# A change to a kernel

A Trainium2 kernel in raw Bass for eight cores. Each change is traced through the code before it is run; then its result is given, and at the end why.

## The inputs

From the reference program:

~~~python
D_MODEL = 1024
BATCH = 8
SEQ = 2048
DEPTH = 1
DEC_BATCH = 128
DEC_SEQ = 8
PAST_LEN = 16384
MIX_WIDTH = D_MODEL
A_HEADS = 4
A_HEAD_DIM = MIX_WIDTH // 2 // A_HEADS
A_WIDTH = A_HEADS * A_HEAD_DIM
B_HEADS = 4
B_HEAD_DIM = MIX_WIDTH // 2 // B_HEADS
B_WIDTH = B_HEADS * B_HEAD_DIM
IN_COLS = 4 * A_WIDTH + 4 * B_WIDTH
D_FF = ((-(-8 * D_MODEL // 3)) + 255) // 256 * 256
PLE_DIM = 256
CHUNK = 32
ROPE_BASE = 10000.0
NORM_EPS = 1e-5
DN_ALPHA = (2.0 * DEPTH) ** 0.25
DN_BETA = (8.0 * DEPTH) ** -0.25
def setup_inputs(seed: int = 0) -> dict:
    key = jax.random.key(seed)
    ks = jax.random.split(key, 24)
    nrm = lambda k, shape, scale: jax.random.normal(k, shape, jnp.float32) * scale
    return {
        "x_prompt": nrm(ks[0], (BATCH, SEQ, D_MODEL), 1.0),
        "x_sample": nrm(ks[1], (DEC_BATCH, DEC_SEQ, D_MODEL), 1.0),
        "p_prompt": nrm(ks[2], (DEPTH, BATCH, SEQ, PLE_DIM), 1.0),
        "p_sample": nrm(ks[3], (DEPTH, DEC_BATCH, DEC_SEQ, PLE_DIM), 1.0),
        "state_hgrn": nrm(ks[4], (DEPTH, DEC_BATCH, A_HEADS, A_HEAD_DIM, A_HEAD_DIM), 0.5),
        "state_ret": nrm(ks[5], (DEPTH, DEC_BATCH, B_HEADS, B_HEAD_DIM, B_HEAD_DIM), 0.5),
        "lb_logits": nrm(ks[6], (DEPTH + 1, A_WIDTH), 0.1),
        "w_in": nrm(ks[7], (DEPTH, D_MODEL, IN_COLS), D_MODEL ** -0.5),
        "a_norm_g": 1.0 + nrm(ks[8], (DEPTH, A_WIDTH), 0.01),
        "b_norm_g": 1.0 + nrm(ks[9], (DEPTH, B_WIDTH), 0.01),
        "b_norm_b": nrm(ks[10], (DEPTH, B_WIDTH), 0.01),
        "w_out": nrm(ks[11], (DEPTH, MIX_WIDTH, D_MODEL), DN_BETA * MIX_WIDTH ** -0.5),
        "ln1_g": 1.0 + nrm(ks[12], (DEPTH, D_MODEL), 0.01),
        "ln1_b": nrm(ks[13], (DEPTH, D_MODEL), 0.01),
        "w_ffn_gate": nrm(ks[14], (DEPTH, D_MODEL, D_FF), D_MODEL ** -0.5),
        "w_ffn_up": nrm(ks[15], (DEPTH, D_MODEL, D_FF), D_MODEL ** -0.5),
        "w_ffn_down": nrm(ks[16], (DEPTH, D_FF, D_MODEL), DN_BETA * D_FF ** -0.5),
        "ln2_g": 1.0 + nrm(ks[17], (DEPTH, D_MODEL), 0.01),
        "ln2_b": nrm(ks[18], (DEPTH, D_MODEL), 0.01),
        "w_ple_proj": nrm(ks[19], (DEPTH, PLE_DIM, D_MODEL), PLE_DIM ** -0.5),
        "w_ple_gate": nrm(ks[20], (DEPTH, D_MODEL, D_MODEL), D_MODEL ** -0.5),
        "b_ple_gate": nrm(ks[21], (DEPTH, D_MODEL), 0.01),
    }
~~~

## The kernel

This version passes the check below. Parts that the changes do not touch are left out, as marked.

~~~python
import collections
import contextlib
import math
import numpy as np
import concourse.bass as bass
import concourse.mybir as mybir
from concourse.bass_utils import run_bass_kernel_spmd
F32 = mybir.dt.float32
BF16 = mybir.dt.bfloat16
AF = mybir.ActivationFunctionType
ALU = mybir.AluOpType
NCORES = 8
D = 1024
DFF = 2816
NT = 17
NTOK = NT * 128
# ... lines 17 to 59 left out
SEMS = (
    "d_tab d_stg0 d_stg1 d_stg2 d_si0 d_si1 d_so0 d_so1 d_cs d_css d_kt0 d_kt1 d_kts d_nsp "
    "init0 init lbd oml consts cast_pool "
    "pe_pr ea ed pe_kv kvd pe_sc scd pe_o nrm pe_ms rln rs pe_ctr ob sq mix sbfA sbfB sta stb "
    "ln scan ex en qd kd sw rt rot lns scans exs els qs ks0 ktes kds s0b vm nrms "
# ... lines 65 to 71 stand in the diff
BTILES = [[0, 1, 2, 3], [4, 5, 6, 7], [8, 9, 10, 11], [12, 13, 14], [15, 16]]
NB = len(BTILES)
BTOK = [(b[0] * 128, len(b) * 128) for b in BTILES]
def n_chunks(G):
    return CHUNKS[G]
def weight_loads():
# ... lines 78 to 84 stand in the diff
    out += [(("wo", k), "pool") for k in range(8)]
    for G in range(NG):
        for part in ("wg", "wu"):
            out += [((part, G, kk), "pool") for kk in range(0, 8, 2)]
# ... lines 89 to 94 left out
LOAD_NO = {name: n for n, (name, _) in enumerate(LOADS)}
MIXER_LOADS = 50
SLOT, USES, BEFORE = [], [], []
for _n in range(len(LOADS)):
    _sl = _n % 2 if _n < MIXER_LOADS else (_n - MIXER_LOADS) % 3
    BEFORE.append(max([_k for _k in range(_n) if SLOT[_k] == _sl], default=None))
# ... lines 101 to 107 left out
def build():
# ... lines 109 to 130 left out
    def src_of(name):
        if name[0] == "x":
            return xT_d[name[1], name[2]], (2, 512)
        if name[0] == "w":
            _, p, grp, kk = name
# ... lines 136 to 153 left out
    with top:
        s = {n: top.enter_context(nc.semaphore(n)) for n in SEMS}
        def sbt(stack, name, shape, dt=F32):
            return stack.enter_context(nc.sbuf_tensor(name, list(shape), dt))
        ps = [top.enter_context(nc.psum_tensor("psb%d" % i, [128, 512], F32)) for i in range(8)]
        hT = sbt(top, "hT", [128, 8, NTOK], BF16)
# ... lines 160 to 164 left out
        def stage_in(e, name):
# ... lines 166 to 169 left out
            src = src_of(name)[0]
            dst = stage_view(name) if name[0] in ("wg", "wu", "wd") else stage[SLOT[n]][:, 0:math.prod(src.shape[1:])]
            e.dma_start(out=dst, in_=src).then_inc(s["d_stg%d" % SLOT[n]], 16)
        def stage_out(e, name, dst, factor=None):
            n = LOAD_NO[name]
            e.wait_ge(s["d_stg%d" % SLOT[n]], 16 * USES[n])
            if CAST_COUNT[name][0] == "act":
                e.activation(out=dst, in_=stage_view(name), func=AF.Copy).then_inc(s["cast_act"], 1)
            elif factor is not None:
                e.tensor_scalar(out=dst, in0=stage_view(name), scalar1=float(factor), scalar2=None, op0=ALU.mult).then_inc(
                    s["cast_" + CAST_COUNT[name][0]], 1)
            else:
                e.tensor_copy(out=dst, in_=stage_view(name)).then_inc(s["cast_" + CAST_COUNT[name][0]], 1)
# ... lines 183 to 185 left out
        phase_mixer(nc, s, ps, locals_of(
            hT=hT, stage=stage, sbt=sbt, tab_d=tab_d, sa_d=sa_d, sb_d=sb_d, nsa_s=nsa_s, nsb_s=nsb_s, nsa_p=nsa_p, nsb_p=nsb_p,
            cs_d=cs_d, css_d=css_d, stage_in=stage_in, stage_out=stage_out, wait_cast=wait_cast))
        phase_ffn(nc, s, ps, locals_of(
            hT=hT, stage=stage, sbt=sbt, x_ap=x_ap, y_ap=y_ap, pT_d=pT_d, ln1g=ln1g,
            ln1b=ln1b, ln2g=ln2g, ln2b=ln2b, bpg=bpg, stage_in=stage_in, stage_out=stage_out, wait_cast=wait_cast))
    return nc
# ... lines 193 to 229 stand in the diff
    return {w: n for n, w in enumerate(names)}
KVN = number(("kv", "skv"))
SCN = number(("sc", "ssc", "inter"))
ON = number(("o", "sintra", "smu"))
MSN = number(("ms", "sms"))
PN, EV = {}, {}
_na, _nd = 0, 0
for _j in range(8):
    for _u in range(16):
        _g = GROUPS[pass_of(_j)][_u // 4]
        _todo = [(_j, _g, _u % 4)] + ([(_j, _g, "s")] if _j in SAMPLE_IT and _u % 4 == 3 else [])
# ... lines 241 to 250 left out
def phase_mixer(nc, s, ps, g):
    hT, stage = g.hT, g.stage
    a1 = contextlib.ExitStack()
    with a1:
# ... lines 255 to 258 left out
        TH = g.sbt(a1, "TH", [128, 4, 512]); SQ = g.sbt(a1, "SQ", [128, 4, 512])
        LF = g.sbt(a1, "LF", [128, 2, 512]); EB = g.sbt(a1, "EB", [128, 2, 512])
        SG = g.sbt(a1, "SG", [128, 4, 512])
        qT = g.sbt(a1, "qT", [128, 4, 512], BF16); kT = g.sbt(a1, "kT", [128, 4, 512], BF16)
        ktok = g.sbt(a1, "ktok", [128, 4, 4, 128], BF16)
        V = [g.sbt(a1, "v%d" % i, [128, 4, 512], BF16) for i in range(2)]
# ... lines 265 to 267 left out
        ob = [g.sbt(a1, "ob%d" % i, [128, 512]) for i in range(2)]
        rs = [g.sbt(a1, "rs%d" % i, [128, 512]) for i in range(2)]
        smask = g.sbt(a1, "smask", [128, 512], BF16)
        epsb = g.sbt(a1, "epsb", [128, 544], BF16)
        onesb = g.sbt(a1, "onesb", [128, 128], BF16)
        elast = g.sbt(a1, "elast", [128, 2, 4, 4]); elS = g.sbt(a1, "elS", [128, 4, 16])
        ca = g.sbt(a1, "ca", [128, 20])
# ... lines 275 to 280 stand in the diff
            return tab[:, o:o + w]
        def hs(h):
            return slice(h * 128, (h + 1) * 128)
        def h4(ap):
            return ap.rearrange("p (h t) -> p h t", h=4)
# ... lines 286 to 288 left out
        S0 = {"A": [wq[:, i * 2048:(i + 1) * 2048].bitcast(F32) for i in range(2)],
              "B": [thf[:, i * 1024:(i + 1) * 1024] for i in range(2)]}
        S0b = {"A": wq[:, 4096:5120], "B": sqf[:, 0:512].bitcast(BF16)}
        vm = {"A": wq[:, 5120:6144].rearrange("p (j c) -> p j c", j=2),
              "B": sqf[:, 512:1024].bitcast(BF16).rearrange("p (j c) -> p j c", j=2)}
        kdS = {"A": h4(wq[:, 6144:6656]), "B": h4(EB[:, 1, 0:256].bitcast(BF16))}
        kteS = {"A": h4(wq[:, 6656:7168]), "B": h4(EB[:, 1, 256:512].bitcast(BF16))}
# ... lines 296 to 299 left out
        csS = oS[:, 0:256].rearrange("p (a t) -> p a t", a=2)
        def s0v(p, i):
            return S0[p][i % 2].rearrange("p (j h v) -> p j h v", j=2, h=4)
        def s0bv(p):
            return S0b[p].rearrange("p (j h v) -> p j h v", j=2, h=4)
        def wgt(j, grp):
# ... lines 306 to 311 stand in the diff
            return float(GAM[h] ** n)
        def sp(e):
            e.dma_start(out=tab[:], in_=g.tab_d).then_inc(s["d_tab"], 16)
            def s0_load(p, i):
                if i >= 2:
                    e.wait_ge(s["d_so%d" % (i % 2)], 16 * ((4 if p == "B" else 0) + i // 2))
                src = g.sa_d if p == "A" else g.sb_d
                e.dma_start(out=S0[p][i % 2], in_=src[i]).then_inc(s["d_si%d" % (i % 2)], 16)
            def s0_store(p, i):
                e.wait_ge(s["kvd"], KVN["skv", p, i, 1] + 1)
                dst = g.nsa_s if p == "A" else g.nsb_s
                e.dma_start(out=dst[i], in_=S0[p][i % 2]).then_inc(s["d_so%d" % (i % 2)], 16)
# ... lines 324 to 342 left out
            e.wait_ge(s["mix"], MSN["sms", "A"] + 1)
# ... lines 344 to 362 left out
        def pe(e):
            def product(p):
                j, grp, idx = p
                n = PN[p]
                bank = ps[n % 3]
# ... lines 368 to 377 left out
                t0 = (j % 4) * 512
                if grp == "v":
                    t0 = 2048 if idx == "s" else t0 + idx * 128
# ... lines 381 to 390 left out
            def kv(w):
# ... lines 392 to 394 left out
                sem, cnt = EV[j, "v", c]
# ... lines 396 to 401 left out
            def sc(w):
# ... lines 403 to 412 left out
            def out(w):
                _, j, h = w
                if ON[w] >= 2:
                    e.wait_ge(s["nrm"], ON[w] - 1)
                e.wait_ge(s["scd"], SCN["sc", j, h] + 1)
                e.wait_ge(s["sbf" + pass_of(j)], 4 * (j % 4) + 3)
                bank = o_bank(w)
                for c in range(4):
                    one = b_first(j, c)
                    r = e.matmul(bank[:, hs(c)], lhsT=V[j % 2][:, c, hs(h)], rhs=scm[:, h, hs(c)], start=(c == 0),
                                 stop=one, skip_group_check=True)
                    if not one:
                        r = e.matmul(bank[:, hs(c)], lhsT=Sbf[:, (4 * j + c) % 5, hs(h)], rhs=qT[:, h, hs(c)], start=False, stop=True,
                                     skip_group_check=True)
                r.then_inc(s["pe_o"], 1)
            def center(w):
# ... lines 429 to 435 stand in the diff
                p = w[1] if w[0] == "sms" else pass_of(w[1])
# ... lines 437 to 443 stand in the diff
                        for h in range(4):
                            r = e.matmul(ps[7][:, hs(h)].rearrange("p (j t) -> p j t", t=8), lhsT=onesb[:],
                                         rhs=epsb[:, 512 + 8 * h:520 + 8 * h][:, None, :].to_broadcast([128, 16, 8]),
                                         start=False, stop=True, skip_group_check=True)
                    else:
                        r = e.matmul(h4(ps[7][:]), lhsT=onesb[:], rhs=epsb[:, hs(w[2])][:, None, :].to_broadcast([128, 4, 128]),
                                     start=False, stop=True, skip_group_check=True)
                r.then_inc(s["pe_ms"], 1)
            def sample_scores(w):
                p = w[1]
                if p == "A":
# ... lines 455 to 461 left out
            def sample_intra(w):
                p = w[1]
                if ON[w] >= 2:
                    e.wait_ge(s["nrm"], ON[w] - 1)
                e.wait_ge(s["scd"], SCN["ssc", p] + 1)
                bank = o_bank(w)
# ... lines 468 to 470 left out
            def sample_inter(w):
                _, p, i = w
                e.wait_ge(s["s0b"], 8 * (p == "B") + i + 1)
# ... lines 474 to 480 left out
            def sample_kv(w):
                _, p, i, q = w
                if i == 0:
                    e.wait_ge(s["d_kts"], 16 * (1 + (p == "B")))
# ... lines 485 to 497 left out
            for it in range(9):
                for u in range(16):
                    if it < 8:
                        grp = GROUPS[pass_of(it)][u // 4]
# ... lines 502 to 525 left out
        def act(e):
            def prod_wait(p):
                e.wait_ge(s["pe_pr"], PN[p] + 1)
            def tanh_f(j, idx):
                prod_wait((j, "f", idx))
                if idx == "s":
                    dst = ob[0][:]
                else:
                    dst = TH[:, idx, :]
                    if j:
                        e.wait_ge(s["kd"], 4 * (j - 1) + idx + 1)
                e.activation(out=dst, in_=ps[PN[j, "f", idx] % 3][:], func=AF.Tanh, scale=0.5).then_inc(s["ea"], 1)
            def silu_q(j, idx):
                prod_wait((j, "q", idx))
                if idx == "s":
                    dst = ob[1][:]
                else:
                    dst = SQ[:, idx, :]
                    if j:
                        e.wait_ge(s["qd"], 4 * (j - 1) + idx + 1)
                e.activation(out=dst, in_=ps[PN[j, "q", idx] % 3][:], func=AF.Silu).then_inc(s["ea"], 1)
            def silu_g(j, idx):
                prod_wait((j, "g", idx))
                if idx == "s":
                    if j == 4:
# ... lines 551 to 559 stand in the diff
                e.wait_ge(s["ea"], EV[j, "f", h][1])
                if n >= 2:
                    e.wait_ge(s["kd"], n - 1)
                e.activation(out=LF[:, n % 2, :], in_=TH[:, h, :], func=AF.Ln, scale=aH[:, h:h + 1], bias=aB[:, h:h + 1]).then_inc(s["ln"], 1)
            def exps(j, h):
                n = 4 * j + h
                e.wait_ge(s["scan"], n + 1)
                if n >= 2:
                    e.wait_ge(s["qd"], n - 1)
                e.activation(out=EB[:, n % 2, :], in_=LF[:, n % 2, :], func=AF.Exp).then_inc(s["ex"], 1)
                e.wait_ge(s["ex"], n + 1)
                e.activation(out=LF[:, n % 2, :], in_=LF[:, n % 2, :], func=AF.Exp, scale=-1.0).then_inc(s["en"], 1)
            def ln_s():
                e.wait_ge(s["ea"], EV[0, "f", "s"][1])
                for h in range(4):
                    r = e.activation(out=rs[1][:, hs(h)], in_=ob[0][:, hs(h)], func=AF.Ln, scale=aH[:, h:h + 1], bias=aB[:, h:h + 1])
                r.then_inc(s["lns"], 1)
            def exps_s():
                e.wait_ge(s["scans"], 1)
                e.activation(out=oS[:], in_=rs[1][:], func=AF.Exp).then_inc(s["exs"], 1)
                e.wait_ge(s["exs"], 1)
                e.activation(out=rs[1][:], in_=rs[1][:], func=AF.Exp, scale=-1.0).then_inc(s["exs"], 1)
            def swap(j, grp, idx):
# ... lines 583 to 589 left out
                bank = ps[PN[p] % 3]
                e.activation(out=sw[n % 2][0:64, :], in_=bank[64:128, :], func=AF.Copy)
                e.activation(out=sw[n % 2][64:128, :], in_=bank[0:64, :], func=AF.Copy).then_inc(s["sw"], 1)
            def turn_keys(j, pr):
                if j < 4:
                    e.wait_ge(s["kd"], 4 * j + 2 * pr + 2)
                else:
                    e.wait_ge(s["rot"], ROT[j, "k", 2 * pr + 1] + 1)
                if j:
                    e.wait_ge(s["pe_kv"], KVN["kv", j - 1, 3] + 1)
                e.dma_start_transpose(out=ktok[:, 2 * pr:2 * pr + 2].rearrange("p h c k -> p (h c) k"),
                                      in_=kT[:, 2 * pr:2 * pr + 2, :].rearrange("p h t -> p (h t)")).then_inc(s["d_kt%d" % pr], 16)
            def turn_sample(p):
                e.wait_ge(s["ktes"], 1 + (p == "B"))
                if p == "B":
                    e.wait_ge(s["pe_kv"], KVN["skv", "A", 7, 1] + 1)
                e.dma_start_transpose(out=kS[:], in_=kteS[p].rearrange("p h t -> p (h t)")).then_inc(s["d_kts"], 16)
            def state_copy(j, c):
# ... lines 608 to 610 left out
                e.wait_ge(s["kvd"], KVN["kv", j, c] + 1)
                e.wait_ge(s["pe_o"], ON["o", j - 1, 3] + 1)
                for h in range(4):
# ... lines 614 to 622 stand in the diff
                    else:
                        e.wait_ge(s["nrm"], ON["smu", "B"] + 1)
                    src = oS[:]
                else:
                    _, j, h = w
                    if pass_of(j) == "A":
                        e.wait_ge(s["pe_o"], ON["o", j, h] + 1)
# ... lines 630 to 680 stand in the diff
                        if u in (5, 6):
                            out_copy(j, u - 5)
                        if u in (6, 7):
                            square(("ms", j, u - 6))
                        if u in (8, 9):
                            if it == 7 and u == 8:
                                root(("sms", "B"))
                            root(("ms", j, u - 8))
                        if u in (10, 11):
                            out_copy(j, u - 8)
                        if u in (11, 12):
                            square(("ms", j, u - 9))
# ... lines 693 to 722 stand in the diff
                            swap(4, "kq"[u // 4 - 1], "s")
                        if u in (8, 10):
# ... lines 725 to 734 stand in the diff
                e.wait_ge(s["pe_pr"], PN[p] + 1)
            def v_evict(j, idx):
                prod_wait((j, "v", idx))
                bank = ps[PN[j, "v", idx] % 3]
                if idx == "s":
                    if j == 4:
                        e.wait_ge(s["vm"], 16)
                        e.wait_ge(s["pe_o"], ON["sintra", "A"] + 1)
                    dst = vS[:]
                else:
                    if j >= 2:
                        e.wait_ge(s["pe_o"], ON["o", j - 2, 3] + 1)
                    dst = V[j % 2][:, idx, :]
                if j < 4:
                    e.tensor_copy(out=dst, in_=bank[:]).then_inc(s["ed"], 1)
                else:
                    vs = tc("vss" if idx == "s" else "vs")
                    e.tensor_tensor(out=h4(dst), in0=h4(bank[:]), in1=vs[:, :, None].to_broadcast([128, 4, 128]),
                                    op=ALU.mult).then_inc(s["ed"], 1)
            def chain(w):
# ... lines 755 to 761 left out
                if n:
                    jp, cp = divmod(n - 1, 4)
                    e.wait_ge(s["kvd"], KVN["kv", jp, cp] + 1)
                for h in range(4):
                    if b_first(j, c):
                        r = e.tensor_copy(out=Z[:, h, :], in_=ps[6][:, hs(h)])
                    else:
                        sc = elast[:, jp % 2, h, cp:cp + 1] if j < 4 else gdec(h, 128)
                        r = e.scalar_tensor_tensor(out=Z[:, h, :], in0=Z[:, h, :], scalar=sc, in1=ps[6][:, hs(h)], op0=ALU.mult, op1=ALU.add)
                r.then_inc(s["kvd"], 1)
                if j < 4 and n != 15:
                    e.wait_ge(s["kvd"], KVN[w] + 1)
                    if j:
                        e.wait_ge(s["pe_o"], ON["o", j - 1, 3] + 1)
# ... lines 776 to 803 left out
                e.tensor_copy(out=oS[:], in_=o_bank(w)[:]).then_inc(s["nrm"], 1)
            def sample_add(w):
# ... lines 806 to 808 left out
                dst = h4(oS[:])[:, :, 16 * i:16 * i + 16]
# ... lines 810 to 828 left out
                e.tensor_tensor(out=oS[:], in0=oS[:], in1=o_bank(w)[:], op=ALU.subtract).then_inc(s["nrm"], 1)
# ... lines 830 to 834 left out
            def qk(j, h):
                n = 4 * j + h
                e.wait_ge(s["ex"], n + 1)
                e.wait_ge(s["ea"], EV[j, "q", h][1])
                if j:
                    e.wait_ge(s["pe_o"], ON["o", j - 1, h] + 1)
                e.tensor_copy(out=elast[:, j % 2, h, :], in_=EB[:, n % 2, 127:512:128])
                e.scalar_tensor_tensor(out=qT[:, h, :], in0=SQ[:, h, :], scalar=aN[:, h:h + 1], in1=EB[:, n % 2, :],
                                       op0=ALU.mult, op1=ALU.mult).then_inc(s["qd"], 1)
                e.wait_ge(s["en"], n + 1)
                if j:
                    e.wait_ge(s["d_kt%d" % (h // 2)], 16 * j)
                e.scalar_tensor_tensor(out=kT[:, h, :], in0=TH[:, h, :], scalar=1.0, in1=LF[:, n % 2, :],
                                       op0=ALU.subtract, op1=ALU.mult).then_inc(s["kd"], 1)
            def scan_s():
                e.wait_ge(s["lns"], 1)
                e.tensor_tensor_scan(out=rs[1][:], data0=rs[0][:], data1=rs[1][:], initial=0.0, op0=ALU.mult, op1=ALU.add).then_inc(s["scans"], 1)
            def qk_s():
                e.wait_ge(s["exs"], 1)
                e.wait_ge(s["ea"], EV[0, "q", "s"][1])
                e.tensor_copy(out=elS[:].rearrange("p h j -> p (h j)"), in_=oS[:, 7:512:8]).then_inc(s["els"], 1)
                e.tensor_tensor(out=qS[:].rearrange("p h t -> p (h t)"), in0=ob[1][:], in1=oS[:], op=ALU.mult).then_inc(s["qs"], 1)
                e.wait_ge(s["exs"], 2)
                e.scalar_tensor_tensor(out=ob[0][:], in0=ob[0][:], scalar=1.0, in1=rs[1][:], op0=ALU.subtract, op1=ALU.mult).then_inc(s["ks0"], 1)
                e.wait_ge(s["ks0"], 1)
                for h in range(4):
                    r = e.tensor_scalar(out=rs[1][:, hs(h)], in0=ob[0][:, hs(h)], scalar1=aN[:, h:h + 1], scalar2=None, op0=ALU.mult)
                r.then_inc(s["ks0"], 1)
                e.wait_ge(s["ks0"], 2)
                e.wait_ge(s["els"], 1)
                e.tensor_tensor(out=kteS["A"].rearrange("p h (j t) -> p (h j) t", t=8), in0=rs[1][:].rearrange("p (n t) -> p n t", t=8),
                                in1=elS[:].rearrange("p h j -> p (h j)")[:, :, None].to_broadcast([128, 64, 8]), op=ALU.mult).then_inc(s["ktes"], 1)
                e.tensor_copy(out=kdS["A"].rearrange("p h t -> p (h t)"), in_=rs[1][:]).then_inc(s["kds"], 1)
            def rotate(j, grp, idx):
# ... lines 869 to 871 left out
                bank = ps[PN[p] % 3]
# ... lines 873 to 883 left out
                e.tensor_tensor(out=view(T0), in0=view(bank[:]), in1=cos, op=ALU.mult).then_inc(s["ed"], 1)
                e.tensor_tensor(out=view(sw[n % 2]), in0=view(sw[n % 2]), in1=sin, op=ALU.mult).then_inc(s["rt"], 1)
                if idx == "s":
                    dst = (qS if grp == "q" else kdS["B"]).rearrange("p h t -> p (h t)")
                    if grp == "q":
                        e.wait_ge(s["pe_sc"], SCN["inter", "A", 7] + 1)
                else:
                    dst = (qT if grp == "q" else kT)[:, idx, :]
                    if grp == "q":
                        e.wait_ge(s["pe_o"], ON["o", j - 1, idx] + 1)
                    else:
                        e.wait_ge(s["pe_sc"], SCN["sc", j - 1, idx] + 1)
                        e.wait_ge(s["d_kt%d" % (idx // 2)], 16 * j)
                e.wait_ge(s["ed"], EV[p][1]); e.wait_ge(s["rt"], n + 1)
                e.tensor_tensor(out=dst, in0=T0, in1=sw[n % 2], op=ALU.add).then_inc(s["rot"], 1)
                if idx == "s" and grp == "k":
                    e.wait_ge(s["rot"], n + 1)
# ... lines 901 to 938 stand in the diff
            e.tensor_tensor(out=oml, in0=tc("l0"), in1=tc("l1"), op=ALU.subtract).then_inc(s["lbd"], 1)
            e.wait_ge(s["oml"], 1)
            e.tensor_scalar(out=aH, in0=oml, scalar1=0.5, scalar2=None, op0=ALU.mult).then_inc(s["consts"], 1)
            e.tensor_scalar(out=aB, in0=oml, scalar1=-0.5, scalar2=1.0, op0=ALU.mult, op1=ALU.add).then_inc(s["consts"], 1)
            e.tensor_scalar(out=aN, in0=oml, scalar1=-0.5, scalar2=None, op0=ALU.mult).then_inc(s["consts"], 1)
            e.wait_ge(s["consts"], 3)
            e.wait_ge(s["init"], 3)
# ... lines 946 to 954 stand in the diff
                        if it == 4 and u == 3:
                            v_evict(4, "s")
                    for w in slot_work(it, u):
                        if w[0] == "kv":
                            chain(w)
                        elif w[0] == "sc":
                            mask(w)
                        elif w[0] == "ssc":
                            sample_mask(w)
                        elif w[0] == "sintra":
                            sample_first(w)
                        elif w[0] == "inter":
                            sample_add(w)
                        elif w[0] == "skv":
# ... lines 969 to 1006 stand in the diff
                        if it == 4 and u in (8, 12):
                            rotate(4, "kq"[u // 4 - 2], "s")
        def pool(e):
            e.memset(smask[:], 1.0).then_inc(s["init0"], 1)
            e.memset(rs[0][:], 1.0).then_inc(s["init0"], 1)
            e.memset(epsc, EPS).then_inc(s["init0"], 1)
            e.wait_ge(s["init0"], 3)
            e.memset(smask[:, 0:512:128], 0.0).then_inc(s["init"], 1)
            e.memset(rs[0][:, 0:512:8], 0.0).then_inc(s["init"], 1)
            e.memset(onesb[:], 1.0).then_inc(s["init"], 1)
            def dst_of(name):
# ... lines 1018 to 1023 left out
                _, p, grp, kk = name
                return (wA if p == "A" else wB)[:, GROUPS[p].index(grp), 2 * kk:2 * kk + 2, :]
            def sample_in(p, i):
                n = 8 * (p == "B") + i
                e.wait_ge(s["d_si%d" % (i % 2)], 16 * (4 * (p == "B") + i // 2 + 1))
                if i:
                    e.wait_ge(s["pe_sc"], SCN["inter", p, i - 1] + 1)
                e.tensor_copy(out=S0b[p], in_=S0[p][i % 2]).then_inc(s["s0b"], 1)
                sem, cnt = EV[0 if p == "A" else 4, "v", "s"]
                e.wait_ge(s[sem], cnt)
                if i:
                    e.wait_ge(s["pe_kv"], KVN["skv", p, i - 1, 1] + 1)
                for jj in range(2):
                    e.tensor_scalar(out=vm[p][:, jj, :], in0=vS[:], scalar1=tc("ind")[:, 2 * i + jj:2 * i + jj + 1], scalar2=None,
                                    op0=ALU.mult).then_inc(s["vm"], 1)
# ... lines 1039 to 1059 left out
def phase_ffn(nc, s, ps, g):
    hT = g.hT
    st_ = contextlib.ExitStack()
    with st_:
# ... lines 1064 to 1086 left out
        def hs(h):
            return slice(h * 128, (h + 1) * 128)
# ... lines 1089 to 1159 left out
        def pe(e):
# ... lines 1161 to 1170 left out
            def gate_up(G, b, c):
                m = CH[G, b, c]
                t0, n = BTOK[b]
# ... lines 1174 to 1184 left out
                bank = u_bank(G, m)
# ... lines 1186 to 1258 left out
        def act(e):
# ... lines 1260 to 1265 left out
            def turn(n):
# ... lines 1267 to 1269 left out
                dst = hT[:, :, hs(n)] if n < NT else h2T[:]
# ... lines 1271 to 1311 left out
        def dve(e):
# ... lines 1313 to 1332 left out
            def norm(n):
                p, t = n % 2, n % NT
                if n == 0:
                    e.wait_ge(s["gsc"], 1); e.wait_ge(s["bsc"], 1)
                if n == NT:
                    e.wait_ge(s["d_gbc"], 32); e.wait_ge(s["d_bbc"], 32)
                e.scalar_tensor_tensor(out=R[:, t, :], in0=R[:, t, :], scalar=mv2[p][:, 0:1], in1=g_bc[:],
                                       op0=ALU.subtract, op1=ALU.mult).then_inc(s["lnc"], 1)
                e.wait_ge(s["rs2"], n + 1); e.wait_ge(s["lnc"], n + 1)
                e.scalar_tensor_tensor(out=R[:, t, :], in0=R[:, t, :], scalar=rs2[p][:, 0:1], in1=b_bc[:],
                                       op0=ALU.mult, op1=ALU.add).then_inc(s["lnr"], 1)
# ... lines 1344 to 1413 left out
        def pool(e):
            def root(n):
                e.wait_ge(s["t2"], n + 1)
                if n >= 2:
                    e.wait_ge(s["lnr"], n - 1)
                e.tensor_tensor(out=rs2[n % 2][:], in0=t2a[n % 2][:], in1=cm05[:, 0:1], op=ALU.pow).then_inc(s["rs2"], 1)
# ... lines 1420 to 1424 left out
            e.tensor_scalar(out=g_bc[:], in0=g_bc[:], scalar1=float(ALPHA), scalar2=None, op0=ALU.mult).then_inc(s["gsc"], 1)
            e.wait_ge(s["d_bbc"], 16)
            e.tensor_scalar(out=b_bc[:], in0=b_bc[:], scalar1=float(ALPHA), scalar2=None, op0=ALU.mult).then_inc(s["bsc"], 1)
# ... lines 1428 to 1450 left out
            for u in range(4, len(LAST)):
                if LAST[u] is not None:
                    root(NT + LAST[u])
# ... lines 1454 to 1460 left out
_CACHE = {}
def make_in_maps(inputs):
# ... lines 1463 to 1469 stand in the diff
        x, xs = f(inputs["x_prompt"][c]), f(inputs["x_sample"][16 * c:16 * c + 16].reshape(128, D))
        states = lambda a: f(a[0, 16 * c:16 * c + 16].reshape(8, 2, 4, 128, 128).transpose(0, 3, 1, 2, 4).reshape(8, 128, 1024))
# ... lines 1472 to 1486 left out
def kernel(**inputs):
# ... lines 1488 to 1492 left out
    rs = res.results
# ... lines 1494 to 1501 left out
~~~

## The check

Each version is built for the chip and then run in the instruction-level simulator with its race detector on. The run must end, and the outputs must be finite and agree with the reference within bounds. A version can fail by a data race, a semaphore race, a deadlock, NaN or inf, wrong values, a read of memory that it has not written, or a refusal by the build. The simulator fills memory that was never written with NaN and refuses most reads of bytes that still belong to an earlier tile.

## Change 1, to the kernel above

~~~diff
--- before.py
+++ after.py
@@ -65,7 +65,7 @@
     "d_x0 d_x1 d_gbc d_bbc d_bpg d_p0 d_y0 d_t0 d_t1 "
     "pe_wo r1 st mv t2 rs2 lnc lnr hb pe_g pe_u sg act pe_dn radd gsc bsc "
     "pTb pe_gt pe_pp gadd gsig gmul y cm").split()
-GROUPS = {"A": "fqvg", "B": "vkqg"}
+GROUPS = {"A": "fqgv", "B": "vkqg"}
 NG = 6
 CHUNKS = (4, 4, 2, 4, 4, 4)
 COL0 = [128 * sum(CHUNKS[:G]) for G in range(NG)]
@@ -78,7 +78,7 @@
     out = [(("x", 0, kk), "pool") for kk in range(4)]
     out += [(("w", "A", "f", kk), "pool") for kk in range(4)]
     out.append((("xs",), "pool"))
-    out += [(("w", "A", grp, kk), "pool") for grp in "qvg" for kk in range(4)]
+    out += [(("w", "A", grp, kk), "pool") for grp in "qgv" for kk in range(4)]
     out.append((("eps",), "pool"))
     out += [(("x", b, kk), "pool") for b in (1, 2, 3) for kk in range(4)]
     out += [(("w", "B", grp, kk), "pool") for grp in "vkqg" for kk in range(4)]
@@ -193,37 +193,45 @@
 def locals_of(**kw):
     return collections.namedtuple("Phase", list(kw))(**kw)
 SAMPLE_IT = {0: "A", 4: "B"}
+SAMPLE_AT = {"A": ((1, 8), (1, 10), (1, 12), (2, 0), (2, 8), (2, 10), (3, 0), (3, 8)),
+             "B": tuple((it, u) for it in (5, 6) for u in (5, 8, 11, 14))}
 def pass_of(j):
     return "A" if j < 4 else "B"
 def slot_work(it, u):
     out = []
     j = it - 1
     if j >= 0:
-        if u < 4:
-            out += [("kv", j, u), ("sc", j, u)]
-        if it in (1, 5) and u == 3:
+        if (it, u) in ((1, 6), (5, 3)):
             out.append(("ssc", pass_of(it)))
-        if it in (1, 5) and u == 4:
+        if (it, u) in ((1, 7), (5, 4)):
             out.append(("sintra", pass_of(it)))
-        if it == 7 and u == 4:
-            out.append(("smu", "B"))
-        if it in (3, 7) and u == 6:
-            out.append(("sms", pass_of(it)))
         if pass_of(j) == "A":
-            at = {5: ("o", j, 0), 6: ("o", j, 1), 7: ("ms", j, 0), 8: ("ms", j, 1), 10: ("o", j, 2), 11: ("o", j, 3),
-                  12: ("ms", j, 2), 13: ("ms", j, 3)}
-            out += [at[u]] if u in at else []
+            if 4 <= u < 8:
+                out.append(("kv", j, u - 4))
+            if 2 <= u < 6:
+                out.append(("sc", j, u - 2))
+            if 8 <= u < 12:
+                out.append(("o", j, u - 8))
+            if (it, u) == (3, 11):
+                out.append(("sms", "A"))
+            if 12 <= u:
+                out.append(("ms", j, u - 12))
         else:
+            if u < 4:
+                out += [("kv", j, u), ("sc", j, u)]
+            if it == 7 and u == 4:
+                out.append(("smu", "B"))
+            if it == 7 and u == 6:
+                out.append(("sms", "B"))
             at = {5: [("o", j, 0)], 6: [("o", j, 1), ("ctr", j, 0)], 7: [("ctr", j, 1), ("ms", j, 0)], 8: [("ms", j, 1)],
                   10: [("o", j, 2)], 11: [("o", j, 3), ("ctr", j, 2)], 12: [("ctr", j, 3), ("ms", j, 2)], 13: [("ms", j, 3)]}
             out += at[u] if u in at else []
-        if it in (1, 2, 5, 6):
-            for q in range(4):
-                i = 4 * (it in (2, 6)) + q
-                if u == (5, 8, 11, 14)[q]:
-                    out += [("inter", pass_of(it), i), ("skv", pass_of(it), i, 0)]
-                if u == (5, 8, 11, 14)[q] + 1:
-                    out.append(("skv", pass_of(it), i, 1))
+        p = pass_of(it)
+        for i, at in enumerate(SAMPLE_AT[p]):
+            if (it, u) == at:
+                out += [("inter", p, i), ("skv", p, i, 0)]
+            if (it, u) == (at[0], at[1] + 1):
+                out.append(("skv", p, i, 1))
     return out
 def number(kinds):
     names = [w for it in range(9) for u in range(16) for w in slot_work(it, u) if w[0] in kinds]
@@ -275,6 +283,10 @@
         qS = g.sbt(a1, "qS", [128, 4, 128], BF16); kS = g.sbt(a1, "kS", [128, 4, 128], BF16)
         vS = g.sbt(a1, "vS", [128, 512], BF16)
         gS = g.sbt(a1, "gS", [128, 512]); oS = g.sbt(a1, "oS", [128, 512])
+        hB = hT[:].rearrange("p a b -> p (a b)")[:, 4 * NTOK:8 * NTOK]
+        SGS = [SG, hB[:, 0:4096].bitcast(F32).rearrange("p (h t) -> p h t", h=4)]
+        ob += [hB[:, 4096 + i * 1024:5120 + i * 1024].bitcast(F32) for i in range(2)]
+        rs += [hB[:, 6144 + i * 1024:7168 + i * 1024].bitcast(F32) for i in range(2)]
         oml, aH, aB, aN, epsc = ca[:, 0:4], ca[:, 4:8], ca[:, 8:12], ca[:, 12:16], ca[:, 16:17]
         def tc(name):
             o, w = TAB[name]
@@ -306,6 +318,14 @@
             return (wA if j < 4 else wB)[:, GROUPS[pass_of(j)].index(grp)]
         def o_bank(w):
             return ps[4 + ON[w] % 2]
+        def ob_of(w):
+            return ob[MSN[w] % depth(w)]
+        def rs_of(w):
+            return rs[MSN[w] % depth(w)]
+        def depth(w):
+            return 4 if (w[1] if w[0] == "sms" else pass_of(w[1])) == "A" else 2
+        def sg_of(j):
+            return SGS[j % 2] if j < 4 else SG
         def b_first(j, c):
             return c == 0 and j in (0, 4)
         def gdec(h, n):
@@ -429,7 +449,7 @@
                 _, j, h = w
                 e.wait_ge(s["ob"], 4 * (j - 4) + h + 1)
                 bank = o_bank(("o", j, h))
-                e.matmul(bank[:], lhsT=tc("ones"), rhs=ob[MSN["ms", j, h] % 2][:], start=False, stop=True,
+                e.matmul(bank[:], lhsT=tc("ones"), rhs=ob_of(("ms", j, h))[:], start=False, stop=True,
                          skip_group_check=True).then_inc(s["pe_ctr"], 1)
             def means(w):
                 n = MSN[w]
@@ -437,7 +457,7 @@
                 e.wait_ge(s["sq"], n + 1)
                 if n:
                     e.wait_ge(s["rln"], n)
-                r = e.matmul(ps[7][:], lhsT=tc("ones"), rhs=ob[n % 2][:], start=True, stop=(p == "A"),
+                r = e.matmul(ps[7][:], lhsT=tc("ones"), rhs=ob_of(w)[:], start=True, stop=(p == "A"),
                              skip_group_check=(p == "B"))
                 if p == "B":
                     if w[0] == "sms":
@@ -551,9 +571,10 @@
                         e.wait_ge(s["mix"], MSN["sms", "A"] + 1)
                     dst = gS[:]
                 else:
-                    if j:
-                        e.wait_ge(s["mix"], MSN["ms", j - 1, idx] + 1)
-                    dst = SG[:, idx, :]
+                    back = 2 if j <= 4 else 1
+                    if j >= back:
+                        e.wait_ge(s["mix"], MSN["ms", j - back, idx] + 1)
+                    dst = sg_of(j)[:, idx, :]
                 e.activation(out=dst, in_=ps[PN[j, "g", idx] % 3][:], func=AF.Silu).then_inc(s["ea"], 1)
             def ln_f(j, h):
                 n = 4 * j + h
@@ -614,9 +635,9 @@
                     r = e.activation(out=Sbf[:, n % 5, hs(h)], in_=Z[:, h, :], func=AF.Copy, scale=gdec(h, 128))
                 r.then_inc(s["sbfB"], 1)
             def square(w):
-                n = MSN[w]
-                if n >= 2:
-                    e.wait_ge(s["pe_ms"], n - 1)
+                n, d = MSN[w], depth(w)
+                if n >= d:
+                    e.wait_ge(s["pe_ms"], n - d + 1)
                 if w[0] == "sms":
                     if w[1] == "A":
                         e.wait_ge(s["scd"], SCN["inter", "A", 7] + 1)
@@ -630,51 +651,51 @@
                     else:
                         e.wait_ge(s["pe_ctr"], 4 * (j - 4) + h + 1)
                     src = o_bank(("o", j, h))[:]
-                e.activation(out=ob[n % 2][:], in_=src, func=AF.Square).then_inc(s["sq"], 1)
+                e.activation(out=ob_of(w)[:], in_=src, func=AF.Square).then_inc(s["sq"], 1)
             def out_copy(j, h):
                 n = MSN["ms", j, h]
                 e.wait_ge(s["pe_o"], ON["o", j, h] + 1)
                 if n >= 2:
                     e.wait_ge(s["pe_ms"], n - 1)
-                e.activation(out=ob[n % 2][:], in_=o_bank(("o", j, h))[:], func=AF.Copy, scale=-1.0).then_inc(s["ob"], 1)
+                e.activation(out=ob_of(("ms", j, h))[:], in_=o_bank(("o", j, h))[:], func=AF.Copy, scale=-1.0).then_inc(s["ob"], 1)
             def root(w):
                 n = MSN[w]
                 p = w[1] if w[0] == "sms" else pass_of(w[1])
                 e.wait_ge(s["pe_ms"], n + 1)
-                if n >= 2:
-                    e.wait_ge(s["mix"], n - 1)
-                e.activation(out=rs[n % 2][:], in_=ps[7][:], func=AF.Ln, bias=epsc if p == "A" else 0.0).then_inc(s["rln"], 1)
+                if n >= depth(w):
+                    e.wait_ge(s["mix"], n - depth(w) + 1)
+                r = rs_of(w)
+                e.activation(out=r[:], in_=ps[7][:], func=AF.Ln, bias=epsc if p == "A" else 0.0).then_inc(s["rln"], 1)
                 e.wait_ge(s["rln"], n + 1)
-                e.activation(out=rs[n % 2][:], in_=rs[n % 2][:], func=AF.Exp, scale=-0.5).then_inc(s["rs"], 1)
+                e.activation(out=r[:], in_=r[:], func=AF.Exp, scale=-0.5).then_inc(s["rs"], 1)
             e.wait_ge(s["lbd"], 1)
             e.activation(out=oml, in_=oml, func=AF.Sigmoid, scale=-1.0).then_inc(s["oml"], 1)
             e.wait_ge(s["consts"], 3)
             for it in range(9):
                 j = it - 1
                 for u in range(16):
+                    if 1 <= it < 5 and u == 0:
+                        exps(j, 3)
+                        if j:
+                            root(("ms", j - 1, 3))
+                        if it == 1:
+                            ln_s()
+                    if 1 <= it < 5 and u == 1:
+                        turn_keys(j, 1)
+                        if it == 1:
+                            exps_s()
+                            turn_sample("A")
                     if it < 4:
-                        if u < 4:
-                            tanh_f(it, u)
-                        if 4 <= u < 8:
-                            silu_q(it, u - 4)
-                        if it == 0 and u == 3:
-                            tanh_f(0, "s")
-                        if it == 0 and u == 7:
-                            silu_q(0, "s")
-                    if it in (3, 7) and u == 5:
-                        square(("sms", pass_of(it)))
-                    if 0 <= j < 4:
-                        if u in (6, 7):
-                            square(("ms", j, u - 6))
-                        if u == 8:
-                            if it == 3:
-                                root(("sms", "A"))
-                            root(("ms", j, 0))
-                            root(("ms", j, 1))
-                        if u in (11, 12):
-                            square(("ms", j, u - 9))
-                        if u in (13, 14):
-                            root(("ms", j, u - 11))
+                        if u < 12:
+                            (tanh_f, silu_q, silu_g)[u // 4](it, u % 4)
+                        if it == 0 and u in (3, 7, 11):
+                            (tanh_f, silu_q, silu_g)[u // 4](0, "s")
+                    if (it, u) == (3, 10):
+                        square(("sms", "A"))
+                    if (it, u) == (7, 5):
+                        square(("sms", "B"))
+                    if 0 <= j < 4 and 8 <= u < 12:
+                        square(("ms", j, u - 8))
                     if j >= 4:
                         if u < 4:
                             state_copy(j, u)
@@ -693,30 +714,25 @@
                         if u in (13, 14):
                             root(("ms", j, u - 11))
                     if it < 4:
-                        if u == 8:
+                        if u == 12:
                             ln_f(it, 0)
                             ln_f(it, 1)
-                        if u == 9:
+                            if it == 3:
+                                root(("sms", "A"))
+                        if u == 13:
                             exps(it, 0)
                             ln_f(it, 2)
-                        if u == 10:
+                        if u == 14:
                             exps(it, 1)
                             ln_f(it, 3)
-                        if u == 11:
+                        if u == 15:
                             exps(it, 2)
-                        if u == 12:
-                            exps(it, 3)
-                            if it == 0:
-                                ln_s()
-                        if u == 13:
                             turn_keys(it, 0)
-                            if it == 0:
-                                exps_s()
-                        if u == 15:
-                            turn_keys(it, 1)
-                            if it == 0:
-                                turn_sample("A")
-                    elif it < 8:
+                    if 0 <= j < 4 and u in (13, 14, 15):
+                        root(("ms", j, u - 13))
+                    if it == 4 and u == 15:
+                        root(("ms", 3, 3))
+                    if 4 <= it < 8:
                         if 4 <= u < 12:
                             swap(it, "kq"[u // 4 - 1], u % 4)
                         if it == 4 and u in (7, 11):
@@ -725,10 +741,10 @@
                             turn_keys(it, u // 2 - 4)
                         if it == 4 and u == 12:
                             turn_sample("B")
-                if it < 8:
+                if 4 <= it < 8:
                     for idx in range(4):
                         silu_g(it, idx)
-                    if it in SAMPLE_IT:
+                    if it == 4:
                         silu_g(it, "s")
         def dve(e):
             def prod_wait(p):
@@ -901,38 +917,44 @@
                     for h in range(4):
                         r = e.tensor_scalar(out=kteS["B"][:, h, :], in0=kdS["B"][:, h, :], scalar1=gdec(h, 8), scalar2=None, op0=ALU.mult)
                     r.then_inc(s["ktes"], 1)
+            def gate(j, h):
+                e.wait_ge(s["sq"], MSN["ms", j, h] + 1)
+                e.wait_ge(s["ea"], EV[j, "g", h][1])
+                e.scalar_tensor_tensor(out=sg_of(j)[:, h, :], in0=o_bank(("o", j, h))[:], scalar=tc("ag")[:, h:h + 1], in1=sg_of(j)[:, h, :],
+                                       op0=ALU.mult, op1=ALU.mult).then_inc(s["nrm"], 1)
             def norm(w):
                 n = MSN[w]
                 _, j, h = w
-                bank = o_bank(("o", j, h))
-                gn = tc("ag" if j < 4 else "bg")
+                r = rs_of(w)
+                t0 = (j % 4) * 512
                 e.wait_ge(s["rs"], n + 1)
-                e.scalar_tensor_tensor(out=rs[n % 2][:], in0=bank[:], scalar=gn[:, h:h + 1], in1=rs[n % 2][:],
-                                       op0=ALU.mult, op1=ALU.mult).then_inc(s["nrm"], 1)
-                e.wait_ge(s["nrm"], ON["o", j, h] + 1)
-                e.wait_ge(s["ea"], EV[j, "g", h][1])
-                t0 = (j % 4) * 512
                 if j < 4:
-                    e.tensor_tensor(out=hT[:, h, t0:t0 + 512], in0=rs[n % 2][:], in1=SG[:, h, :], op=ALU.mult).then_inc(s["mix"], 1)
-                else:
-                    e.scalar_tensor_tensor(out=hT[:, 4 + h, t0:t0 + 512], in0=rs[n % 2][:], scalar=tc("bb")[:, h:h + 1], in1=SG[:, h, :],
+                    e.wait_ge(s["nrm"], ON["o", j, h] + 1)
+                    e.tensor_tensor(out=hT[:, h, t0:t0 + 512], in0=sg_of(j)[:, h, :], in1=r[:], op=ALU.mult).then_inc(s["mix"], 1)
+                else:
+                    e.scalar_tensor_tensor(out=r[:], in0=o_bank(("o", j, h))[:], scalar=tc("bg")[:, h:h + 1], in1=r[:],
+                                           op0=ALU.mult, op1=ALU.mult).then_inc(s["nrm"], 1)
+                    e.wait_ge(s["nrm"], ON["o", j, h] + 1)
+                    e.wait_ge(s["ea"], EV[j, "g", h][1])
+                    e.scalar_tensor_tensor(out=hT[:, 4 + h, t0:t0 + 512], in0=r[:], scalar=tc("bb")[:, h:h + 1], in1=SG[:, h, :],
                                            op0=ALU.add, op1=ALU.mult).then_inc(s["mix"], 1)
             def norm_s(p):
                 n = MSN["sms", p]
+                r_s = rs_of(("sms", p))
                 gn = tc("ag" if p == "A" else "bg")
                 e.wait_ge(s["rs"], n + 1)
                 for h in range(4):
-                    r = e.scalar_tensor_tensor(out=rs[n % 2][:, hs(h)], in0=oS[:, hs(h)], scalar=gn[:, h:h + 1], in1=rs[n % 2][:, hs(h)],
+                    r = e.scalar_tensor_tensor(out=r_s[:, hs(h)], in0=oS[:, hs(h)], scalar=gn[:, h:h + 1], in1=r_s[:, hs(h)],
                                                op0=ALU.mult, op1=ALU.mult)
                 r.then_inc(s["nrms"], 1)
                 e.wait_ge(s["nrms"], 1 + (p == "B"))
                 if p == "A":
                     e.wait_ge(s["ea"], EV[0, "g", "s"][1])
-                    e.tensor_tensor(out=hT[:, 0:4, 2048:2176], in0=h4(rs[n % 2][:]), in1=h4(gS[:]), op=ALU.mult).then_inc(s["mix"], 1)
+                    e.tensor_tensor(out=hT[:, 0:4, 2048:2176], in0=h4(r_s[:]), in1=h4(gS[:]), op=ALU.mult).then_inc(s["mix"], 1)
                 else:
                     e.wait_ge(s["ea"], EV[4, "g", "s"][1])
                     for h in range(4):
-                        r = e.scalar_tensor_tensor(out=hT[:, 4 + h, 2048:2176], in0=rs[n % 2][:, hs(h)], scalar=tc("bb")[:, h:h + 1],
+                        r = e.scalar_tensor_tensor(out=hT[:, 4 + h, 2048:2176], in0=r_s[:, hs(h)], scalar=tc("bb")[:, h:h + 1],
                                                    in1=gS[:, hs(h)], op0=ALU.add, op1=ALU.mult)
                     r.then_inc(s["mix"], 1)
             e.wait_ge(s["d_tab"], 16)
@@ -946,9 +968,19 @@
             for it in range(9):
                 j = it - 1
                 for u in range(16):
-                    if it < 4 and 8 <= u < 12:
-                        v_evict(it, u - 8)
-                        if it == 0 and u == 11:
+                    if 1 <= it < 5 and u == 0:
+                        qk(j, 3)
+                        if j:
+                            norm(("ms", j - 1, 2))
+                    if 1 <= it < 5 and u == 1:
+                        if j:
+                            norm(("ms", j - 1, 3))
+                        if it == 1:
+                            scan_s()
+                            qk_s()
+                    if it < 4 and 12 <= u:
+                        v_evict(it, u - 12)
+                        if it == 0 and u == 15:
                             v_evict(0, "s")
                     if 4 <= it < 8 and u < 4:
                         v_evict(it, u)
@@ -969,38 +1001,32 @@
                             sample_state(w)
                         elif w[0] == "smu":
                             sample_center(w)
-                    if it in (3, 7) and u == 8:
+                    if 0 <= j < 4 and 9 <= u < 13:
+                        gate(j, u - 9)
+                    if (it, u) in ((3, 13), (7, 8)):
                         norm_s(pass_of(it))
-                    if 0 <= j < 4:
-                        if u in (8, 9):
-                            norm(("ms", j, u - 8))
-                        if u == 13:
-                            norm(("ms", j, 2))
-                        if u == 15:
-                            norm(("ms", j, 3))
+                    if 0 <= j < 4 and u in (14, 15):
+                        norm(("ms", j, u - 14))
+                    if it == 4 and u == 15:
+                        norm(("ms", 3, 2))
+                        norm(("ms", 3, 3))
                     if j >= 4:
                         if u in (9, 10):
                             norm(("ms", j, u - 9))
                         if u in (14, 15):
                             norm(("ms", j, u - 12))
                     if it < 4:
-                        if u == 9:
+                        if u == 12:
                             scan(it, 0)
                             scan(it, 1)
-                        if u == 10:
+                        if u == 13:
                             qk(it, 0)
                             scan(it, 2)
-                        if u == 11:
+                        if u == 14:
                             qk(it, 1)
                             scan(it, 3)
-                        if u == 12:
+                        if u == 15:
                             qk(it, 2)
-                        if u == 13:
-                            qk(it, 3)
-                            if it == 0:
-                                scan_s()
-                        if u == 14 and it == 0:
-                            qk_s()
                     elif it < 8:
                         if 5 <= u < 13:
                             rotate(it, "kq"[(u - 1) // 4 - 1], (u - 1) % 4)
@@ -1463,7 +1489,7 @@
     tab, eps, cs, css = host_tables(inputs)
     f = lambda a: np.ascontiguousarray(np.asarray(a, dtype=np.float32))
     w_in = f(inputs["w_in"][0])
-    cols = [1, 0, 2, 3, 6, 5, 4, 7]
+    cols = [1, 0, 3, 2, 6, 5, 4, 7]
     wl = np.stack([w_in[:, 512 * c:512 * c + 512].reshape(4, 2, 128, 512).transpose(0, 2, 1, 3).reshape(4, 128, 1024) for c in cols], 0)
     maps = []
     for c in range(NCORES):
~~~

### Trace

1. Hunks in order.
   - `GROUPS["A"]` becomes "fqgv".
   - The A weights load in order q, g, v.
   - `slot_work` is re-timed. For A: sc at u 2–5, kv at 4–7, o at 8–11, ms at 12–15, sms at (3,11), and samples follow `SAMPLE_AT`.
   - `hB` aliases hT blocks 4–7 as a second SG, ob[2..3] and rs[2..3].
   - Helpers `ob_of`, `rs_of`, `depth`, `sg_of` are added, and center and means use them.
   - `silu_g` waits on `mix` two iterations back for j up to 4.
   - square, out_copy and root take the depth.
   - The ACT loop is re-timed: silu_g at u 8–11 for it<4, `exps(j,3)` in the next iteration, root(3,3) at (4,15).
   - DVE gains `gate`; norm, qk and v_evict move.
   - The host `cols` swap 2 and 3.

2. Does the group order still name the right columns? The old list `[1, 0, 2, 3]` meant f=1, q=0, v=2, g=3. "fqgv" therefore needs 1, 0, 3, 2, which is the new list. `dst_of` and `wgt` index by `GROUPS[p].index(grp)`. Closed.

3. Bounds and life of `hB`. It is 4·2176 = 8704 bf16 wide. SG takes 0–4096, ob 4096–6144 and rs 6144–8192, so all fit. The printed writes to hT blocks 4–7 in this phase are `norm` for j≥4, from (5,9), and `norm_s("B")`. The last A readers, norm(3,2) and norm(3,3), wait for `rs`, which needs the means read of ob; they run earlier on the same DVE queue, and before it writes hT each pass-B `norm` waits for its own `nrm` increment, issued after them, and `norm_s("B")` for its own `nrms`. No pass-B write overtakes them.

4. Does the depth change from 4 to 2 break reuse? MSN runs 0–7 for j=0,1, then sms A = 8, j=2 is 9–12 and j=3 is 13–16; B starts at 17. Entry 17 uses ob[1], last used by entry 13, and waits for `pe_ms` ≥ 16. Entry 18 uses ob[0], last used by 16, and waits for 17. The rs slots wait on `mix` in the same way. This holds.

5. Is the `sq` order consistent in it=3? ACT squares ms(2,0) at u=8, ms(2,1) at 9, then sms and ms(2,2) at 10, while sms has number 8. `means` for sms waits for `sq` ≥ 9, which the square of ms(2,0) already meets. Could PE read ob[0] too early? PE first issues o(2,3), ON=12, which waits for `nrm` ≥ 11, so gate(2,1) has finished. That gate waits for `sq` ≥ MSN+1 = 11, and the 11th increment is the sms square. The mismatch is covered by that chain.

6. it=1 sample work. `exps(0,3)` and `ln_s` run at ACT (1,0), `turn_keys(0,1)` and `exps_s` at (1,1). DVE runs qk(0,3), then scan_s and qk_s. turn_keys(0,1) needs kd 4, from qk(0,3), which needs `exps(0,3)` and `silu_q(0,3)`, both already issued ahead of it. scan_s needs lns, exps_s needs scans, qk_s needs exs, turn_sample needs ktes. There is no cycle. Square(0,0) overwrites ob[0] at (1,8), after turn_sample has seen `ktes`, which follows the DVE read of ob[0].

7. kv, sc and Sbf. qk(j,3) finishes at DVE u=0 of the next iteration, ahead of sc(j,3) at u=5. `chain` needs elast of j from c=0 on, at u=4. The Sbf slot (n+1)%5 is protected by the `pe_o` wait on o(j-1,3). `out` needs sbfA ≥ 4(j%4)+3, met by the chain at u=6. Good.

8. SG reuse: silu_g(2,idx) writes SG after `mix` reports ms(0,idx); silu_g(4,idx) waits on ms(2,idx), the last user of that buffer. For j=5, back is 1. The counts agree.

9. Product banks when ACT evicts late. `bank = ps[n % 3]`, so product n must wait until product n−3 has been evicted. The wait itself is in left-out lines, but without it the bank would be overwritten before its reader. For it<4 the last group is now v, evicted by DVE at u 12–15 in step with PE: v3 needs v0, evicted at DVE u=12 ahead of that slot's remaining work. No trouble there, and root(j,3) is held over to the next iteration.

10. it=4 has GROUPS["B"] = "vkqg", so g0..g3 are the products of u=12,13,14,15, with g "s" also in u=15. g3 is three products after g0 and shares its bank. Only `silu_g(4,0)` evicts g0. On ACT that stands after the u loop: `if 4 <= it < 8: for idx in range(4): silu_g(it, idx)`. So it issues after all of ACT's u=15 work.

11. What does ACT do at (4,15)? First root(3,2), under `u in (13, 14, 15)`, then `if it == 4 and u == 15: root(("ms", 3, 3))`. The second has n=16 and waits `e.wait_ge(s["pe_ms"], n + 1)`, that is 17. The 17th means is ("ms",3,3), which `slot_work(4,15)` gives through `if 12 <= u: out.append(("ms", j, u - 12))`.

12. PE order at (4,15). The printed start of the slot is `if it < 8: grp = GROUPS[pass_of(it)][u // 4]`, so the product is dealt with first; the dispatch of slot work falls in the left-out lines after it. PE thus reaches product g3 before means(3,3). g3 waits for g0's eviction, by silu_g(4,0). ACT cannot reach that until root(3,3) passes, which needs means(3,3), behind g3 on PE. That is a cycle of two in-order streams.

13. Can another instruction break the cycle? g0 has no other reader. means(3,3) is issued once, at u=15. `pe_ms` is incremented only by means. The PE page's reordering covers LDWEIGHTS only, and MATMULs stay in program order. In the old code for it=4, means(3,3) came at u=13, beside product g1, whose bank had held q3, evicted by rotate on DVE; ACT then reached silu_g freely. Moving the means to u=15 creates the cycle.

14. DVE at (4,15) also stops, since norm(3,3) waits for `rs`, which root(3,3) would give. Nothing races before this point in the lines shown. What remains open is the left-out PE dispatch: had slot work preceded the product, means(3,3) would issue in time.

15. Weighing: aliasing, depth and sq numbering all close. The cycle at (4,15) among product g3, silu_g(4,0), root(3,3) and means(3,3) is met on every schedule, given product-first order. The forecast is a deadlock.

Verdict before the run: it deadlocks (chance of passing: 13 in 100).

### Result

The version deadlocked.

~~~text
DeadlockException: Deadlock detected!
simulate(): machine quiescent with 5 timeline(s) still parked — deadlock:
  Core 0: PE waits for ACT, ACT waits for DVE, DVE waits for PE.
  Core 0: PE is stuck at I-588 (EventSemaphore, just before kernel.py:460): rln (Sem130) is 0 and must be >= 1. ACT I-2796 (Activation, kernel.py:668) would add 1, but comes 3 instructions after I-2793, where ACT is stuck; 33 more instructions would add to it.
  Core 0: ACT is stuck at I-2793 (EventSemaphore, just before kernel.py:584): kd (Sem145) is 4 and must be >= 5. DVE I-3776 (TensorScalarPtr, kernel.py:863) would add 1, but comes 14 instructions after I-3762, where DVE is stuck; 11 more instructions would add to it.
  Core 0: DVE is stuck at I-3762 (EventSemaphore, just before kernel.py:838): pe_kv (Sem123) is 9 and must be >= 10. PE I-593 (Matmult, kernel.py:509) would add 1, but comes 5 instructions after I-588, where PE is stuck; 54 more instructions would add to it.
  Core 0: PL is stuck at I-5109 (EventSemaphore, just before kernel.py:1063): pe_kv (Sem123) is 9 and must be >= 10. PE I-593 (Matmult, kernel.py:509) would add 1, but comes 5 instructions after I-588, where PE is stuck; 54 more instructions would add to it.
  Core 0: SP is stuck at I-5308 (EventSemaphore, just before kernel.py:343): kvd (Sem124) is 9 and must be >= 10. DVE I-3768 (TensorScalarPtr, kernel.py:838) would add 1, but comes 6 instructions after I-3762, where DVE is stuck; 54 more instructions would add to it.
~~~

## Trying a fix

At (1,13) PE stands in means("ms",0,1), n = 1, which waits for rln 1, the Ln of root("ms",0,0). ACT reaches that root only after `ln_f(it, 2)`, n = 6, which waits for kd 5 from qk(1,0). DVE issues qk(1,0) after the slot's sample_state(skv,A,2,1), which needs pe_kv 10 (4 kv, then skv number 9). PE issues that skv after means(0,1), since `slot_work` lists ms first. Pool and SP only follow. The re-timing set this off by placing root after the exps and ln_f calls of its slot. A repair must issue the ready root first; its input comes from u = 12, so no product or sample order changes. The cycle of steps 10 to 13 is the same slip: root("ms",3,3) stands before silu_g(4,0), so it moves behind the gates.

~~~diff
--- before.py
+++ after.py
@@ -714,4 +714,6 @@
                         if u in (13, 14):
                             root(("ms", j, u - 11))
+                    if 0 <= j < 4 and u in (13, 14, 15):
+                        root(("ms", j, u - 13))
                     if it < 4:
                         if u == 12:
@@ -729,8 +731,4 @@
                             exps(it, 2)
                             turn_keys(it, 0)
-                    if 0 <= j < 4 and u in (13, 14, 15):
-                        root(("ms", j, u - 13))
-                    if it == 4 and u == 15:
-                        root(("ms", 3, 3))
                     if 4 <= it < 8:
                         if 4 <= u < 12:
@@ -747,4 +745,5 @@
                     if it == 4:
                         silu_g(it, "s")
+                        root(("ms", 3, 3))
         def dve(e):
             def prod_wait(p):
~~~

Root(j,0) needs only means(j,0) of u = 12, so PE gets rln before ACT waits for kd. At it = 4 the gates are evicted before root(3,3); their mix waits name j = 2 and the first sample pass, both finished. Root order and every count stay the same. The remaining risk is a left-out Pool or SP order that does not suit the later A samples, or a race in the aliased hT blocks. That risk is moderate. Chance of passing: 72 in 100.

The patched version passed the check.

The run passed with all three hunks together, in the simulator and not on a chip. Root(j,0) now precedes the `kd` wait, which removes the reported fault. No run tested the third hunk alone, and the (4,15) cycle it answers rests on a left-out dispatch. "Needs only means(j,0)" is false: `if n >= depth(w):` adds a met `mix` wait. "Must issue" is too strong: by the printed lines, skv ahead of ms would also break the reported cycle, though no run tried it. The patch puts `exps` and `ln_f` of these slots behind a root.

## Why change 1 failed

The rule, from code and message: an in-order engine parked on a wait cannot reach its later increment. A root whose input is ready therefore belongs ahead of a wait that depends on it through other engines.

In the original kernel ACT issued root(0,0) at u=8 of it=1, ahead of `ln_f(1, 2)`.

The Trainium skill's page on debugging hangs lists unsatisfiable semaphore waits as a cause, so a hang is expected on a chip too.

The trace in hindsight. The forecast reached the outcome by a wrong cause: the run stops at (1,13), not (4,15).

Step 15 is false in "met on every schedule": the run never reaches (4,15). Of the deciding steps, 12 and 13 rest on product-before-slot-work, whose dispatch is left out; step 14 admitted this.

Step 6 tested u=0, u=1 and the reuse of `ob[0]` at u=8 of it=1, and closed without running u=13, where the moved sample, root and qk meet.

The second cycle stays likely, but no run showed it. The patched version lacks it in either dispatch order: root(3,3) now follows `silu_g(4, "s")`, so the gates free the product banks before ACT waits for means(3,3).

The first result does not settle the aliasing and depth steps; the patched version ran with them and passed.

To carry over. When slots of a software pipeline are re-timed, list every engine's instructions in order for each slot that holds several kinds of work, and follow each wait to the instruction ahead of its increment, in every iteration where the mix of work in a slot differs.
